# A change to a kernel

A Trainium2 kernel in Tile for eight cores. Each change is traced through the code before it is run; then its result is given, and at the end why.

## The inputs

From the reference program:

~~~python
D_MODEL = 2048
BATCH = 1
SEQ = 256
DEPTH = 1
CHUNK = 64
N_MEM = 256
POOL_WINDOWS = (2, 4, 8, 16)
POOL_GROUPS = len(POOL_WINDOWS)
POOL_WIDTH = D_MODEL
POOL_GROUP_DIM = POOL_WIDTH // POOL_GROUPS
SSD_EXPAND = 2
SSD_INNER = SSD_EXPAND * D_MODEL
SSD_HEAD_DIM = 64
SSD_HEADS = SSD_INNER // SSD_HEAD_DIM
SSD_GROUPS = 8
SSD_STATE = 128
SSD_CONV = 4
SSD_CONV_DIM = SSD_INNER + 2 * SSD_GROUPS * SSD_STATE
N_BRANCH = 2
IN_COLS = POOL_WIDTH + SSD_INNER + SSD_CONV_DIM + SSD_HEADS + N_BRANCH * D_MODEL
X_HEADS = 4
X_HEAD_DIM = 128
X_WIDTH = X_HEADS * X_HEAD_DIM
D_FF = 5632
EPS = 1e-6
kernel_name = "hybrid_pool_ssd_macaron_sandwich_block"
~~~

The reference program's inputs, by name, type and shape, before any split over the cores:

~~~text
x: bfloat16 [1, 256, 2048]
mem: bfloat16 [1, 256, 2048]
ffn1_pre_g: bfloat16 [1, 2048]
ffn1_w1: bfloat16 [1, 2048, 5632]
ffn1_w3: bfloat16 [1, 2048, 5632]
ffn1_w2: bfloat16 [1, 5632, 2048]
ffn1_post_g: bfloat16 [1, 2048]
mix_pre_g: bfloat16 [1, 2048]
w_in: bfloat16 [1, 2048, 16448]
b_gate: bfloat16 [1, 4096]
pool_w: bfloat16 [1, 4, 512, 512]
pool_scale: bfloat16 [1, 2048]
w_pool_out: bfloat16 [1, 2048, 2048]
conv_w: bfloat16 [1, 4, 6144]
conv_b: bfloat16 [1, 6144]
dt_bias: bfloat16 [1, 64]
a_log: bfloat16 [1, 64]
d_skip: bfloat16 [1, 64]
ssd_norm_g: bfloat16 [1, 4096]
w_ssd_out: bfloat16 [1, 4096, 2048]
w_mix_out: bfloat16 [1, 2048, 2048]
mix_post_g: bfloat16 [1, 2048]
xattn_pre_g: bfloat16 [1, 2048]
mem_norm_g: bfloat16 [1, 2048]
w_q: bfloat16 [1, 2048, 512]
w_k: bfloat16 [1, 2048, 512]
w_v: bfloat16 [1, 2048, 512]
w_xo: bfloat16 [1, 512, 2048]
xattn_post_g: bfloat16 [1, 2048]
ffn2_pre_g: bfloat16 [1, 2048]
ffn2_w1: bfloat16 [1, 2048, 5632]
ffn2_w3: bfloat16 [1, 2048, 5632]
ffn2_w2: bfloat16 [1, 5632, 2048]
ffn2_post_g: bfloat16 [1, 2048]
~~~

## The kernel

This version passes the check below. Parts that the changes do not touch are left out, as marked.

~~~python
import numpy as np
import ml_dtypes
import concourse.bass as bass
from concourse import mybir
BF = mybir.dt.bfloat16
F32 = mybir.dt.float32
H = mybir.dt.float16
I32 = mybir.dt.int32
ALU = mybir.AluOpType
ACT = mybir.ActivationFunctionType
AX = mybir.AxisListType
GROUPS = [list(range(8))]
ALL = ("core_a", "core_b", "hbm")
EPS = 1e-6
D = 2048
KT = 16
BIG = 8
NWT = 7
RSLAT = 3.8
AGLAT = 4.0
AG2LAT = 4.5
def input_shard_spec():
# ... lines 23 to 42 left out
def _consts():
    i = np.arange(128)
    ident = np.eye(128)
    upper = (i[:, None] <= i[None, :]).astype(np.float32)
    strict = (i[:, None] > i[None, :]).astype(np.float32)
    ones = np.ones((128, 128))
    sel = (i[:, None] % 16 == np.arange(16)[None, :]).astype(np.float32)
    eps = np.zeros((128, 128))
    eps[0] = np.float16(EPS * D)
    eps[1] = np.float16(EPS * D - eps[0, 0])
    q = np.arange(136)[None, :]
    fan = (((q - 7) % 8 == 0) & ((q - 7) // 8 == i[:, None] % 16)).astype(np.float32)
    seg = (i[None, :] % 8 == i[:, None]).astype(np.float32)
    blk = (i[:, None] // 8 == i[None, :] // 8) / D
    c = np.concatenate([ident, upper, strict, ones, ones / D, ones / 512.0, sel, eps, fan, seg, blk], axis=1)
    return c.astype(np.float16)
def _pool_table():
    t = np.arange(256)
    out = np.zeros((8, 128, 3, 128), np.float32)
    for pid in range(8):
        w = (2, 4, 8, 16)[pid // 2]
        lo = np.maximum(t + 1 - w, 0)
        cnt = (t + 1 - lo).astype(np.float32)
        s = np.arange(256)
        m = ((s[:, None] <= t[None, :]) & (s[:, None] >= lo[None, :])) / cnt[None, :]
        m = m - np.eye(256)
        out[pid, :, 0] = m[0:128, 0:128]
        out[pid, :, 1] = m[0:128, 128:256]
        out[pid, :, 2] = m[128:256, 128:256]
    return out.reshape(8 * 128, 3 * 128).astype(np.float16)
def kernel(tc, ins, outs):
    with tc.sbuf_pool(name="sb", bufs=1) as sb, tc.psum_pool(name="pp", bufs=8) as pp:
        Kernel(tc, ins, outs, sb, pp).build()
class Order:
    def __init__(self):
        self.now, self.tasks, self.events, self.pending = 0.0, [], {}, []
    def add(self, rank, gen):
        self.tasks.append([rank, gen, self.now, None])
    def fire(self, name, delay):
        self.pending.append((name, delay))
    def run(self):
        while self.tasks:
            def usable(t):
                return max(t[2], self.events.get(t[3], 1e9) if t[3] else 0.0)
# ... lines 87 to 106 left out
class Kernel:
    def __init__(self, tc, ins, outs, sb, pp):
        self.tc, self.nc, self.sb, self.pp = tc, tc.nc, sb, pp
        self.ins, self.outs = ins, outs
        self.loads, self.depth = [], 5
        self.wgs, self.w2s = [], []
    def ps(self, shape, dtype=F32, name="ps"):
        n = int(np.prod(shape[1:]))
        full = 512 if dtype == F32 else 1024
        t = self.pp.tile([128, full], dtype, name=name, tag="ps")
        v = t[0:shape[0], 0:n]
        if len(shape) == 3:
            v = v.rearrange("p (a b) -> p a b", a=shape[1])
        return v
    def big(self, name, dtype=H):
        return self.sb.tile([128, 2048], dtype, name=name, tag="big4", bufs=BIG)
    def wt(self, name):
        return self.sb.tile([128, 8320], BF, name=name, tag="wt", bufs=NWT)
    def t2k(self, name, dtype=F32):
        n = 512 if dtype == F32 else 1024
        return self.sb.tile([128, n], dtype, name=name, tag="t2k", bufs=5)
    def t1k(self, name, dtype=H):
        n = 256 if dtype == F32 else 512
        return self.sb.tile([128, n], dtype, name=name, tag="t1k", bufs=6)
    def mm(self, out, lhsT, rhs, start, stop, after=None):
        r = self.nc.tensor.matmul(out, lhsT, rhs, start=start, stop=stop, skip_group_check=True)
        if after is not None:
            self.tc.add_manual_dep(
                r.ins, after.ins.name,
                mybir.DependencyInfo(mybir.DependencyClass.NoSync, mybir.DependencyReason.DATA),
                reason="bank start first")
        return r
    def bias_mm(self, out, row):
        self.mm(out, self.biasR[:], self.ident[0:64, row:row + 1].to_broadcast([64, 128]), start=True, stop=False)
    def load(self, out, in_, depth=3):
        d = self.nc.sync.dma_start(out, in_)
        if len(self.loads) >= (self.depth or depth):
            self.tc.add_manual_dep(
                d.ins, self.loads[-(self.depth or depth)].ins.name,
                mybir.DependencyInfo(mybir.DependencyClass.Sync, mybir.DependencyReason.DATA),
                reason="bounded load backlog")
        self.loads.append(d)
        return d
    @staticmethod
    def bc(ap, axis, n):
        u = ap.unsqueeze(axis)
        shape = list(u.shape)
        shape[axis] = n
        return u.to_broadcast(shape)
    def send(self, pairs, stream, repeat=None, rearrange=None, sizes=None):
        tc = self.tc
        with tc.collective(replica_groups=GROUPS, shared_outs=[o for o, _ in pairs], sems=1, stream=stream) as cc:
            (r,) = cc.sems
            n = 0
            for o, i in pairs:
                n += cc.remote_dma_broadcast_einops(o, i, remote_sem=r, repeat=repeat, rearrange=rearrange, sizes=sizes)
            cc.wait_inc(r, n, acquire=[o for o, _ in pairs])
    def setup(self):
        nc, sb, ins = self.nc, self.sb, self.ins
        pg = nc.gpsimd.partition_id()
        ctab = nc.inline_tensor(_consts(), name="ctab")
        ptab = nc.inline_tensor(_pool_table(), name="ptab")
        c = sb.tile([128, 1304], H, name="cpack")
        nc.scalar.dma_start(c[:], ctab[:, :])
        self.ident, self.U, self.Mst = (c[:, i * 128:(i + 1) * 128] for i in range(3))
        self.mask = self.U
        self.ones, self.onesD, self.ones512 = (c[:, (3 + i) * 128:(4 + i) * 128] for i in range(3))
        self.sel = c[:, 768:784]
        self.epsM, self.fan, self.seg, self.blkH = c[:, 784:912], c[:, 912:1048], c[:, 1048:1176], c[:, 1176:1304]
        self.identB = sb.tile([128, 128], BF, name="identB")
        nc.vector.tensor_copy(self.identB[:], self.ident)
        self.selB = sb.tile([128, 16], BF, name="selB")
        nc.vector.tensor_copy(self.selB[:], self.sel)
        self.onesDB = sb.tile([128, 128], BF, name="onesDB")
        nc.vector.tensor_copy(self.onesDB[:], self.onesD)
        self.ones512B = sb.tile([128, 128], BF, name="ones512B")
        nc.vector.tensor_copy(self.ones512B[:], self.ones512)
        self.gT = sb.tile([128, 8, 16], F32, name="gT")
        names = ["ffn1_pre_g", "ffn1_post_g", "mix_pre_g", "mix_post_g", "xattn_pre_g", "xattn_post_g", "ffn2_pre_g", "ffn2_post_g"]
        self.g = {nme: self.gT[:, v, :] for v, nme in enumerate(names)}
        row0 = sb.tile([16, 128], BF, name="row0", tag="t256", bufs=3)
        nc.scalar.dma_start(row0[:], ins[names[0]][0, :].rearrange("(k p) -> k p", p=128))
        p0 = self.ps([128, 16], BF, "gps0")
        nc.tensor.transpose(p0, row0[:], self.identB[0:16, 0:16])
        nc.vector.tensor_copy(self.gT[:, 0, :], p0)
        rows = sb.tile([128, 128], BF, name="rows", tag="t256", bufs=3)
        for v, nme in enumerate(names):
            if v:
                nc.gpsimd.dma_start(rows[(v - 1) * 16:v * 16, :], ins[nme][0, :].rearrange("(k p) -> k p", p=128))
        rows2 = sb.tile([128, 128], BF, name="rows2", tag="t256", bufs=3)
        nc.gpsimd.memset(rows2[:], 0.0)
        memg = sb.tile([128, 16], BF, name="memg")
        nc.gpsimd.dma_start(memg[:], ins["mem_norm_g"][0, :].rearrange("(p k) -> p k", p=128))
        self.memg = sb.tile([128, 16], F32, name="memgf")
        cw = ins["conv_w"][0]
        for j in range(4):
            nc.gpsimd.dma_start(rows2[16 + j * 4:20 + j * 4, :],
                                cw[j:j + 1, bass.ds(pg * 512, 512)].rearrange("j (i p) -> (j i) p", p=128))
        nc.gpsimd.dma_start(rows2[32:36, :], cw[:, bass.ds(4096 + pg * 128, 128)])
        nc.gpsimd.dma_start(rows2[36:40, :], cw[:, bass.ds(5120 + pg * 128, 128)])
        nc.gpsimd.dma_start(rows2[40:44, :], ins["ssd_norm_g"][0, :].rearrange("(k p) -> k p", p=128))
        nc.gpsimd.dma_start(rows2[44:48, :], ins["pool_scale"][0, :].rearrange("(k p) -> k p", p=128))
        bt = sb.tile([64, 128], BF, name="biasR")
        nc.gpsimd.memset(bt[:], 0.0)
        cb, bg = ins["conv_b"], ins["b_gate"]
        for r, src in ((0, cb[:, bass.ds(pg * 512, 512)]), (4, cb[:, bass.ds(4096 + pg * 128, 128)]),
                       (5, cb[:, bass.ds(5120 + pg * 128, 128)]), (32, bg[:, bass.ds(pg * 256, 256)]),
                       (34, bg[:, bass.ds(2048 + pg * 256, 256)])):
            v = src.rearrange("a (i p) -> (a i) p", p=128)
            nc.gpsimd.dma_start(bt[r:r + v.shape[0], :], v)
        hv = sb.tile([128, 3, 8], BF, name="hv")
        for i, nme in enumerate(("dt_bias", "a_log", "d_skip")):
            nc.gpsimd.dma_start(hv[:, i, :], ins[nme][0, :].partition_broadcast(128))
        self.Mp = sb.tile([128, 3, 128], H, name="Mp")
        nc.gpsimd.dma_start(self.Mp[:].rearrange("p a b -> p (a b)"), ptab[bass.ds(pg * 128, 128), :])
        xo = sb.tile([32, 2048], BF, name="xo", tag="big4", bufs=BIG)
        for h in range(2):
            nc.gpsimd.dma_start(xo[h * 16:(h + 1) * 16, :], ins["x"][0, bass.ds(h * 128 + pg * 16, 16), :])
        self.memgb = memg
        rg = sb.tile([8, 256], BF, name="rg")
        nc.gpsimd.dma_start(rg[:], ins["ffn2_post_g"][0, :].rearrange("(s j) -> s j", s=8))
        self.rg = rg
        self.pre = rows, rows2, bt, hv, xo
    def setup2(self):
        nc, sb = self.nc, self.sb
        rows, rows2, bt, hv, xo = self.pre
        p1 = self.ps([128, 112], BF, "gps")
        nc.tensor.transpose(p1, rows[0:112, :], self.identB[0:112, 0:112])
        nc.vector.tensor_copy(self.gT[:, 1:8, :].rearrange("p a b -> p (a b)"), p1)
        self.vT = sb.tile([128, 48], F32, name="vT")
        p2 = self.ps([128, 128], BF, "gps2")
        nc.tensor.transpose(p2, rows2[:], self.identB[:])
        nc.vector.tensor_copy(self.vT[:], p2[:, 0:48])
        nc.vector.tensor_copy(self.memg[:], self.memgb[:])
        self.ng = self.vT[:, 40:44]
        self.pscale = self.vT[:, 44:48]
        for nme in ("ffn1_post_g",):
            nc.vector.tensor_scalar(self.g[nme], self.g[nme], 0.5, None, ALU.mult)
        nc.vector.tensor_scalar(bt[0:32, :], bt[0:32, :], 0.5, None, ALU.mult)
        self.biasR = bt
        self.dtb = hv[:, 0, :]
        self.negA = sb.tile([128, 8], F32, name="negA")
        nc.scalar.activation(self.negA[:], hv[:, 1, :], ACT.Exp)
        nc.vector.tensor_scalar(self.negA[:], self.negA[:], -1.0, None, ALU.mult)
        self.hD = sb.tile([128, 8], F32, name="hD")
        nc.vector.tensor_scalar(self.hD[:], hv[:, 2, :], 1.0, None, ALU.mult)
        self.diagD = sb.tile([128, 4, 128], BF, name="diagD")
        for i in range(4):
            for o in (0, 1):
                q = slice(o * 64, o * 64 + 64)
                nc.vector.tensor_scalar(self.diagD[q, i, :], self.identB[q, :], self.hD[q, 2 * i + o:2 * i + o + 1], None, ALU.mult)
        self.blk = sb.tile([128, 128], F32, name="blk")
        nc.vector.tensor_copy(self.blk[:], self.blkH)
        p4 = self.ps([128, 256], name="gSps")
        self.mm(p4, self.seg[0:8, :], self.rg[:], start=True, stop=True)
        self.gS = sb.tile([128, 256], BF, name="gS")
        nc.scalar.activation(self.gS[:], p4, ACT.Copy, scale=0.5)
        self.diag = sb.tile([128, 24, 128], BF, name="diag")
        for j in range(4):
            for i in range(6):
                col = 16 + j * 4 + i if i < 4 else (32 + j if i == 4 else 36 + j)
                nc.vector.tensor_scalar(self.diag[:, j * 6 + i, :], self.identB[:], self.vT[:, col:col + 1], 0.5, ALU.mult, ALU.mult)
        p3 = self.ps([128, 16, 32], BF, "xops")
        for k in range(KT):
            nc.tensor.transpose(p3[:, k, :], xo[:, k * 128:(k + 1) * 128], self.identB[0:32, 0:32])
        self.hT = []
        for h in range(2):
            t = sb.tile([128, 16, 16], F32, name=f"hT{h}")
            nc.vector.tensor_copy(t[:], p3[:, :, h * 16:(h + 1) * 16])
            self.hT.append(t)
    def row_stats(self, src, name):
        xt = src
        sq = self.big(name + "sq", BF)
        ss = self.sb.tile([128, 2], F32, name=name + "ss", tag="ss2", bufs=3)
        self.nc.scalar.activation(sq[:], xt, ACT.Square, accum_out=ss[:, 0:1])
        return ss
    def row_scale(self, src, ss, name):
        self.rsqrt_sum(ss[:, 1:2], ss[:, 0:1])
        xn = self.big(name + "n")
        self.nc.vector.tensor_scalar(xn[:], src, ss[:, 1:2], None, ALU.mult)
        return xn
    def row_flip(self, xn, dst, gain, name, cs=range(4), strided=False):
        nc = self.nc
        for c in cs:
            p = self.ps([128, 4, 128], H, name + "T")
            for k in range(4):
                kk = c * 4 + k
                nc.tensor.transpose(p[:, k, :], xn[:].rearrange("t (p k) -> t k p", k=16)[:, kk, :] if strided
                                    else xn[:, kk * 128:(kk + 1) * 128], self.ident)
            if c % 2 == 0:
                nc.vector.tensor_tensor(dst[:, c * 4:c * 4 + 4, :], p, self.bc(gain[:, c * 4:c * 4 + 4], 2, 128), ALU.mult)
            else:
                for k in range(4):
                    kk = c * 4 + k
                    nc.scalar.activation(dst[:, kk, :], p[:, k, :], ACT.Copy, scale=gain[:, kk:kk + 1])
    def load_w13(self, w1, w3, gs=(0, 1, 2)):
        if 0 in gs:
            self.wgs.append([])
        for g in gs:
            if g == 2:
                continue
            t = self.wt(f"wg{g}")[:, 0:8192].rearrange("p (k n) -> p k n", k=16)
            for k in range(0, 16, 4):
                for i, w in enumerate((w1, w3)):
                    self.load(t[:, k:k + 4, i * 256:(i + 1) * 256],
                              w[0, k * 128:(k + 4) * 128, g * 256:(g + 1) * 256].rearrange("(k p) n -> p k n", p=128))
            self.wgs[-1].append(t)
        if 2 not in gs:
            return
        t = self.wt("wg2")[:, 0:6144].rearrange("p (k n) -> p k n", k=16)
        for k in (slice(0, 4), slice(4, 8), slice(8, 12), slice(12, 16)):
            r1, r3 = (w[0].rearrange("(k p) n -> p k n", p=128)[:, k, :] for w in (w1, w3))
            self.load(t[:, k, 0:192], r1[:, :, 512:704])
            self.load(t[:, k, 192:384], r3[:, :, 512:704])
        self.wgs[-1].append(t)
    def load_w2(self, w2):
        ts = [self.wt(f"w2{i}")[:, 0:6144].rearrange("p (k n) -> p k n", k=3) for i in range(2)]
        for k in range(5):
            for c in (slice(0, 1024), slice(1024, 2048)):
                self.load(ts[k // 3][:, k % 3, c], w2[0, k * 128:(k + 1) * 128, c])
        self.load(ts[1][0:64, 2, :], w2[0, 640:704, :])
        self.w2s.append([ts[k // 3][:, k % 3, :] if k < 5 else ts[1][0:64, 2, :] for k in range(6)])
    def wcol(self, g, k, j, i=0):
        o = i * 256 + j * 128 if g < 2 else j * 128
        return self.wg[g][:, k, o:o + 128]
    def gate_pair(self, a, b, hid):
        nc = self.nc
        shape = list(a.shape)
        n = int(np.prod(shape[1:]))
        th = self.t1k("th", F32)[0:shape[0], 0:n]
        if len(shape) == 3:
            th = th.rearrange("p (a b) -> p a b", a=shape[1])
        nc.scalar.activation(th, a, ACT.Tanh, scale=0.5)
        nc.vector.scalar_tensor_tensor(th, th, 1.0, a, ALU.add, ALU.mult)
        nc.vector.scalar_tensor_tensor(hid, th, 0.5, b, ALU.mult, ALU.mult)
    def tail_pair(self, a, hid4, hid5):
        nc = self.nc
        n = a[0].shape[1]
        b = self.t1k("tb", F32)[:, 0:n]
        nc.scalar.activation(b[0:64, :], a[1][64:128, :], ACT.Copy)
        nc.scalar.activation(b[64:128, :], a[2][0:64, :], ACT.Copy)
        c = self.t1k("tc", F32)[0:64, 0:n]
        nc.scalar.activation(c, a[2][64:128, :], ACT.Copy)
        self.gate_pair(a[1][0:64, :], c, hid5)
        self.gate_pair(a[0], b, hid4)
    def up_both(self, xT, g):
        hid = self.hid1
        if g < 2:
            accs = [self.ps([128, 2, 256], name=f"acc{j}") for j in range(2)]
            first = [None, None]
            for k in range(KT):
                for j in range(2):
                    for i in range(2):
                        r = self.mm(accs[j][:, i, :], self.wcol(g, k, j, i), xT[:, k, :], start=(k == 0 and i == 0),
                                    stop=(k == KT - 1), after=first[j])
                        first[j] = first[j] or r
            for j in range(2):
                self.gate_pair(accs[j][:, 0, :], accs[j][:, 1, :], hid[:, g * 2 + j, :])
            return
        a = [self.ps([128, 256], name=f"acc{j}") for j in range(3)]
        for j in (1, 2, 0):
            for k in range(KT):
                self.mm(a[j], self.wcol(2, k, j), xT[:, k, :], start=(k == 0), stop=(k == KT - 1))
        self.tail_pair(a, hid[:, 4, :], hid[0:64, 5, :])
    def ffn_up(self, h, u):
        hid = self.hid2[:, :, h * 128:(h + 1) * 128]
        for g in range(3):
            acc = self.ps([128, 4, 128], name="acc")
            for o, j, i in ((0, 0, 0), (1, 0, 1), (2, 1, 0), (3, 1, 1)) if g < 2 else ((1, 1, 0), (2, 2, 0), (0, 0, 0)):
                for k in range(KT):
                    self.mm(acc[:, o, :], self.wcol(g, k, j, i), self.ush(u, k), start=(k == 0), stop=(k == KT - 1))
                    if k % 4 == 3:
                        yield 0.265, 0.0
            pr = acc.rearrange("p (a b) t -> p a b t", b=2)
            if g < 2:
                self.gate_pair(pr[:, :, 0, :], pr[:, :, 1, :], hid[:, g * 2:g * 2 + 2, :])
            else:
                self.tail_pair([acc[:, j, :] for j in range(3)], hid[:, 4, :], hid[0:64, 5, :])
    def down(self, h, lhs, ws, name, dtype=H, scale=1.0):
        f = self.big(name, dtype)
        n = len(ws)
        for cg in range(4):
            p = self.ps([128, 512], name=name + "ps")
            for k, w in enumerate(ws):
                q = w.shape[0]
                self.mm(p, lhs[0:q, k, :], w[:, cg * 512:(cg + 1) * 512], start=(k == 0), stop=(k == n - 1))
                if k % 2 and k < n - 1:
                    yield 0.54, 0.0
            if cg % 2 == 0:
                self.nc.vector.tensor_scalar(f[:, cg * 512:(cg + 1) * 512], p, scale, None, ALU.mult)
            else:
                self.nc.scalar.activation(f[:, cg * 512:(cg + 1) * 512], p, ACT.Copy, scale=scale)
            if cg < 3:
                yield 0.54, 0.0
        self.rv[h] = rv = self.big(f"rv{h}", dtype)
        self.send([(rv[:], f[:])], f"s{h}", rearrange="R (S t) f -> S (R t) f", sizes={"t": 16})
        self.order.fire(f"rs{h}", RSLAT)
        yield 0.54, 0.0
    @staticmethod
    def ush(u, k):
        return u[:].rearrange("p (r k t) -> p r k t", r=8, k=16)[:, :, k, :]
    def reduce_tokens(self, h, dtype=H):
        rv = self.rv[h]
        sel = self.sel if dtype == H else self.selB[:]
        p = self.ps([128, 16, 16], name="fT")
        for k in range(KT):
            self.mm(p[:, k, :], rv[:, k * 128:(k + 1) * 128], sel, start=True, stop=True)
        return p
    def add_eps(self, p):
        self.mm(p, self.epsM, self.onesD[:, 0:p.shape[-1]], start=False, stop=True)
    def meansq(self, sq):
        p = self.ps([128, 16], name="ssq")
        for k in range(KT):
            self.mm(p, self.onesDB[:], sq[:, k, :], start=(k == 0), stop=False)
        self.add_eps(p)
        return p
    def rsqrt(self, out, x):
        v = self.nc.vector
        n = int(np.prod(out.shape[1:]))
        q = self.sb.tile([128, 128], F32, name="nq", tag="nq", bufs=2)[0:out.shape[0], 0:n]
        t = self.sb.tile([128, 128], F32, name="nt", tag="nt", bufs=1)[0:out.shape[0], 0:n]
        v.tensor_scalar(out.bitcast(I32), x.bitcast(I32), -0.5, 1596263007.0, ALU.mult, ALU.add)
        v.tensor_tensor(q, out, out, ALU.mult)
        v.tensor_tensor(q, q, x, ALU.mult)
        v.tensor_scalar(t, q, 0.5828467011451721, -1.6297098398208618, ALU.mult, ALU.add)
        v.tensor_tensor(t, t, q, ALU.mult)
        v.scalar_tensor_tensor(out, t, 2.048787832260132, out, ALU.add, ALU.mult)
    def rsqrt_sum(self, out, ss):
        n = int(np.prod(out.shape[1:]))
        x = self.sb.tile([128, 4], F32, name="nx", tag="nx", bufs=2)[0:out.shape[0], 0:n]
        self.nc.vector.tensor_scalar(x, ss, 1.0 / D, EPS, ALU.mult, ALU.add)
        self.rsqrt(out, x)
    def rstd(self, p, eps, n=16):
        r = self.sb.tile([128, 16], F32, name="rstd", tag="rstd", bufs=4)
        self.rsqrt(r[:, 0:n], p)
        return r
    def bnd_tile(self, name, dtype=F32):
        return self.sb.tile([128, 16, 16], dtype, name=name, tag="bf" if dtype == F32 else "bb", bufs=3)
    def post_norm(self, p, h, gpost):
        nc = self.nc
        sq = self.bnd_tile("sq", BF)
        nc.scalar.activation(sq[:], p, ACT.Square)
        fg = self.bnd_tile("fg")
        nc.vector.tensor_tensor(fg[:], p, self.bc(gpost, 2, 16), ALU.mult)
        yield 0.42, 0.6
        r = self.rstd(self.meansq(sq), EPS)
        nc.vector.tensor_tensor(fg[:], fg[:], self.bc(r[:], 1, 16), ALU.mult)
        nc.vector.tensor_tensor(self.hT[h][:], self.hT[h][:], fg[:], ALU.add)
    def pre_norm(self, h, gpre, dtype=H):
        nc = self.nc
        sq = self.bnd_tile("sq2", BF)
        nc.scalar.activation(sq[:], self.hT[h][:], ACT.Square)
        hg = self.bnd_tile("hg")
        nc.vector.tensor_tensor(hg[:], self.hT[h][:], self.bc(gpre, 2, 16), ALU.mult)
        yield 0.42, 2.9
        r = self.rstd(self.meansq(sq), EPS)
        u = self.bnd_tile("u", dtype)
        nc.vector.tensor_tensor(u[:], hg[:], self.bc(r[:], 1, 16), ALU.mult)
        self.u[h] = u
    def gather_u(self, h, dtype=H):
        ua = self.big(f"ua{h}", dtype)
        self.send([(ua[:].rearrange("p (r k t) -> p r k t", r=8, k=16), self.u[h][:])], f"s{h}", repeat="R p k t -> S p R k t")
        self.us[h] = ua
        self.order.fire(f"u{h}", 2.2 + AGLAT)
    def chain1(self, h):
        yield f"rs{h}"
        p = self.reduce_tokens(h)
        yield from self.post_norm(p, h, self.g["ffn1_post_g"])
        yield from self.pre_norm(h, self.g["mix_pre_g"])
        self.gather_u(h)
        yield 0.42, 0.0
    def load_kv(self, part):
        ins = self.ins
        if part == 0:
            t = self.wt("kvw")
            self.memr = t[:, 4096:6144]
            self.load(self.memr, ins["mem"][0])
            self.wkv = [t[:, i * 2048:(i + 1) * 2048].rearrange("p (k n) -> p k n", k=16) for i in range(2)]
            return
        for i, nme in enumerate(("w_k", "w_v")):
            self.load(self.wkv[i], ins[nme][0].rearrange("(p k) n -> p k n", p=128))
    def memory_norm(self):
        self.mt = self.big("memT")
        ss = self.row_stats(self.memr, "mem")
        self.memn = self.row_scale(self.memr, ss, "mem")
    def memory_kv(self, part):
        nc, sb = self.nc, self.sb
        mv = self.mt[:].rearrange("p (k t) -> p k t", k=16)
        for c in () if part else range(2):
            self.row_flip(self.memn, mv, self.memg, "mem", (2 * c, 2 * c + 1), True)
            yield 0.55, 0.0
        if not part:
            return
        kv = sb.tile([128, 2, 128], H, name="kv")
        for i in range(2):
            wv = self.wkv[i]
            p = self.ps([128, 128], name="kvps")
            for k in range(KT):
                if i == 0:
                    self.mm(p, wv[:, k, :], mv[:, k, :], start=(k == 0), stop=(k == KT - 1))
                else:
                    self.mm(p, mv[:, k, :], wv[:, k, :], start=(k == 0), stop=(k == KT - 1))
                if k % 4 == 3:
                    yield 0.265, 0.0
            nc.vector.tensor_copy(kv[:, i, :], p)
        yield "u1"
        self.kva = sb.tile([128, 8, 2, 128], H, name="kva")
        self.send([(self.kva[:], kv[:])], "kv", repeat="R p a m -> S p R a m")
        yield 0.0, 0.0
    def load_win(self):
        ps = self.nc.sync.partition_id()
        rows = self.ins["w_in"][0].rearrange("(k p) n -> p k n", p=128)
        def view(t, n):
            return t[:, 0:16 * n].rearrange("p (k n) -> p k n", k=16)
        def part(t, o, base, n, step):
            for k in range(0, 16, step):
                self.load(t[:, k:k + step, o:o + n], rows[:, k:k + step, bass.ds(base + ps * n, n)])
        self.wbc = view(self.wt("wbc"), 520)
        part(self.wbc, 0, 10240, 128, 4)
        part(self.wbc, 128, 11264, 128, 4)
        self.wxs = view(self.wt("wxs"), 512)
        part(self.wxs, 0, 6144, 512, 2)
        part(self.wbc, 256, 0, 256, 4)
        part(self.wbc, 512, 12288, 8, 16)
        self.wz = view(self.wt("wz"), 512)
        part(self.wz, 0, 2048, 512, 2)
        self.wga = view(self.wt("wga"), 512)
        part(self.wga, 0, 12352, 256, 4)
        part(self.wga, 256, 14400, 256, 4)
    def load_mix(self):
        sb, ins = self.sb, self.ins
        self.pw = sb.tile([128, 2, 512], BF, name="pw")
# ... lines 539 to 541 left out
        ws = m2[:, 0:8192].rearrange("p (k n) -> p k n", k=32)
# ... lines 543 to 548 left out
        self.wp, self.ws = wp, ws
        self.wmix = [m1[:, 4096 + k * 2048:4096 + (k + 1) * 2048] for k in range(2)]
        for k in range(2):
            for c in (slice(0, 1024), slice(1024, 2048)):
                self.load(self.wmix[k][:, c], ins["w_mix_out"][0, k * 128:(k + 1) * 128, c])
    def silu(self, acc, dst, n, half):
        nc = self.nc
        th = self.t2k("th2")[:, 0:n * 128].rearrange("p (a b) -> p a b", a=n)
        nc.scalar.activation(th, acc, ACT.Tanh, scale=half)
        nc.vector.scalar_tensor_tensor(dst, th, 1.0, acc, ALU.add, ALU.mult)
    def cols(self, name, h, n, w, o, bias=None):
        u = self.us[h]
        p = self.ps([128, n, 128], name=name)
        self.acc[name] = p
        for i in range(n):
            if bias is not None:
                self.bias_mm(p[:, i, :], bias + i)
            for k in range(KT):
                self.mm(p[:, i, :], w[:, k, o + i * 128:o + (i + 1) * 128], self.ush(u, k),
                        start=(bias is None and k == 0), stop=(k == KT - 1))
                if k % 4 == 3 and (k < KT - 1 or i < n - 1):
                    yield 0.265, 0.0
    def proj(self, h):
        nc, sb, st, order = self.nc, self.sb, self.st[h], self.order
        u = self.us[h]
        xb = sb.tile([128, 6, 131], H, name=f"xb{h}", tag="xb", bufs=2)
# ... lines 575 to 591 left out
        pN = sb.tile([128, 256], H, name=f"pN{h}", tag="pN", bufs=2)
        dt = sb.tile([128, 6, 8], F32, name=f"dt{h}", tag="dt", bufs=2)
# ... lines 594 to 596 left out
        nc.scalar.activation(z, z, ACT.Exp, scale=-1.0)
# ... lines 598 to 616 left out
        ab = sb.tile([128, 8], H, name="ab", tag="ab", bufs=2)
# ... lines 618 to 632 left out
    def proj_gates(self, h):
        yield from self.cols("gt", h, 4, self.wga, 0, bias=32)
        tg = self.t2k("tg")
        self.nc.scalar.activation(tg[:], self.acc["gt"].rearrange("p a b -> p (a b)"), ACT.Tanh, scale=0.5)
        self.st[h]["tg"] = tg
        self.order.fire(f"g{h}", 1.0)
        yield 0.265, 0.0
    def pool(self, h):
        nc, st = self.nc, self.st
# ... lines 642 to 650 left out
        pT = self.sb.tile([128, 2, 128], H, name="pT", tag="pT", bufs=1)
# ... lines 652 to 667 left out
    def ssd(self, h):
        nc, sb, st = self.nc, self.sb, self.st
        s = st[h]
        sT = sb.tile([128, 6, 128], H, name=f"sT{h}", tag="sT", bufs=2)
        s["sT"] = sT
        s["w"] = []
        def conv(i0, n):
            cv = self.ps([128, n, 128], name="cv")
            for i in range(n):
                c = i0 + i
                self.bias_mm(cv[:, i, :], c)
                for j in range(4):
                    self.mm(cv[:, i, :], self.diag[:, j * 6 + c, :], s["xb"][:, c, j:j + 128], start=False, stop=(j == 3))
                if i < n - 1:
                    yield 0.33, 0.0
            self.silu(cv, sT[:, i0:i0 + n, :], n, 1.0)
        def decay(srcs, cb, name):
            e = self.t2k(name, H)
            ev = e[:].rearrange("p (a b) -> p a b", a=8)
            for b in range(2):
                p = self.ps([128, 4, 128], name=name + "ps")
                for n, (l, rr) in enumerate(srcs(b)):
                    self.mm(p, l, rr, start=(n == 0), stop=(n == len(srcs(b)) - 1))
                nc.scalar.activation(ev[:, b * 4:(b + 1) * 4, :], p, ACT.Exp)
            nc.vector.tensor_tensor(ev, ev, self.bc(cb, 1, 8), ALU.mult)
            return ev
# ... lines 694 to 698 left out
        cbm = sb.tile([128, 128], H, name="cbm", tag="t256", bufs=3)
        nc.vector.tensor_tensor(cbm[:], p, self.mask, ALU.mult)
        if h == 1:
            p = self.ps([128, 128], name="cb2")
            self.mm(p, st[0]["sT"][:, 4, :], sT[:, 5, :], start=True, stop=True)
            cb2 = sb.tile([128, 128], H, name="cb2s", tag="t256", bufs=3)
# ... lines 705 to 722 left out
        X = sb.tile([128, 512], H, name=f"X{h}", tag="X", bufs=2)
# ... lines 724 to 727 left out
        first = None
# ... lines 729 to 731 left out
        for n, (src, wv) in enumerate(s["w"]):
            X = st[src]["X"]
# ... lines 734 to 741 left out
        sq = self.t1k("ysq", BF)
# ... lines 743 to 748 left out
        rs = sb.tile([128, 128], F32, name="yrs", tag="yrs", bufs=1)
# ... lines 750 to 761 left out
    def mix_out(self, h):
        nc, sb, st = self.nc, self.sb, self.st
# ... lines 764 to 783 left out
        m = sb.tile([128, 2, 128], H, name="m", tag="m", bufs=1)
# ... lines 785 to 799 left out
    def load_xattn(self):
        ins = self.ins
        self.wq = self.wt("wq")[:, 0:8192].rearrange("p (k n) -> p k n", k=16)
        v = ins["w_q"][0].rearrange("(k p) n -> p k n", p=128)
        for c in range(0, 16, 2):
            self.load(self.wq[:, c:c + 2, :], v[:, c:c + 2, :])
        t = self.wt("wxo")
        self.wxo = [t[:, hd * 2048:(hd + 1) * 2048] for hd in range(4)]
        for hd in range(4):
            for c in (slice(0, 1024), slice(1024, 2048)):
                self.load(self.wxo[hd][:, c], ins["w_xo"][0, hd * 128:(hd + 1) * 128, c])
    def chain2(self, h):
        nc, sb = self.nc, self.sb
# ... lines 813 to 823 left out
        qT = sb.tile([128, 4, 32], H, name="qT", tag="qT", bufs=1)
# ... lines 825 to 831 left out
        st = sb.tile([128, 4], F32, name="sst", tag="sst", bufs=2)
        scale = 1.0 / float(np.sqrt(128.0))
# ... lines 834 to 838 left out
        pr = sb.tile([128, 256], H, name="pr", tag="pr", bufs=1)
# ... lines 840 to 844 left out
        pT = sb.tile([128, 2, 128], H, name="prTs", tag="prT", bufs=1)
# ... lines 846 to 851 left out
        oT = sb.tile([128, 4, 16], H, name="oT", tag="oT", bufs=1)
# ... lines 853 to 859 left out
        yield from self.post_norm(ap, h, self.g["xattn_post_g"])
        yield from self.pre_norm(h, self.g["ffn2_pre_g"], BF)
        self.gather_u(h, BF)
        self.order.fire(f"v{h}", 2.2 + AGLAT)
        yield 0.42, 0.0
    def seg_rows(self, h):
        nc, sb = self.nc, self.sb
        yield f"v{h}"
        hz = self.big(f"hz{h}")
        nc.gpsimd.memset(hz[:], 0.0)
        hv = hz[:].rearrange("p (k t s) -> p k t s", k=16, s=8)
        for g in range(8):
            nc.vector.tensor_copy(hv[:, 2 * g:2 * g + 2, :, g], self.hT[h][:, 2 * g:2 * g + 2, :])
        yield 0.0, 5.0
        p = self.ps([128, 256], name="hS")
        for c in range(2):
            for g in range(8):
                k = 2 * g + c
                self.mm(p[:, c * 128:(c + 1) * 128], hz[:, k * 128:(k + 1) * 128], self.ident, start=(g == 0), stop=(g == 7))
            yield 0.53, 0.0
        hS = sb.tile([128, 256], H, name=f"hS{h}", tag="hS", bufs=2)
# ... lines 881 to 884 left out
    def chain3(self, h):
        nc, sb = self.nc, self.sb
# ... lines 887 to 893 left out
        ss = sb.tile([128, 2], F32, name="fss", tag="ss2", bufs=3)
        sq = self.t1k("fsq", BF)
        nc.scalar.activation(sq[:, 0:256], p, ACT.Square, accum_out=ss[:, 0:1])
        yield 1.06, 0.8 + 2.0 * (1 - h)
        q = self.ps([128, 1], name="fms")
        self.mm(q, self.blk[:], ss[:, 0:1], start=True, stop=False)
        self.add_eps(q)
        r = self.sb.tile([128, 16], F32, name="rstd", tag="rstd", bufs=4)
        self.rsqrt(r[:, 0:1], q)
        t = self.t1k("ft", F32)
        nc.vector.scalar_tensor_tensor(t[:], p, r[:, 0:1], self.gS[:], ALU.mult, ALU.mult)
        o = self.t1k("fo", BF)
        nc.vector.tensor_tensor(o[:, 0:256], t[:], self.hS[h][:], ALU.add)
        oa = self.big(f"oa{h}", BF)
        self.send([(oa[:].rearrange("p (r f) -> p r f", r=8), o[:, 0:256])], f"s{h}", repeat="R p f -> S p R f")
        nc.sync.dma_start(self.outs[0][0, h * 128:(h + 1) * 128, :].rearrange("(r t) (s j) -> (t s) r j", r=8, s=8),
                          oa[:].rearrange("p (r f) -> p r f", r=8))
        yield 0.1, 0.0
    def build(self):
        E = mybir.EngineType
        self.hS, self.st, self.us, self.u, self.rv, self.acc = [None] * 2, [{}, {}], [None] * 2, [None] * 2, [None] * 2, {}
        self.order = Order()
        with self.tc.manual_schedule(engines={E.PE, E.Activation, E.DVE}):
            self.order.add(9, self.main())
            for h in range(2):
                self.order.add(h, self.chain1(h))
                self.order.add(2 + 2 * h, self.ssd(h))
                self.order.add(3 + 2 * h, self.pool(h))
                self.order.add(6 + h, self.mixer_tail(h))
                self.order.add(h, self.chain2(h))
                self.order.add(h, self.chain3(h))
                self.order.add(8.5, self.seg_rows(h))
            self.order.run()
    def mixer_tail(self, h):
        yield from self.mix_out(h)
        self.order.fire(f"m{h}", 0.0)
        yield 0.0, 0.0
    def main(self):
        ins = self.ins
        xs = self.wt("xs")
        xTt = xs[:, 0:4096].bitcast(H).rearrange("p (k t) -> p k t", k=16)
        xr = [xs[:, 4096 + h * 2048:4096 + (h + 1) * 2048] for h in range(2)]
        for h in range(2):
            self.nc.sync.dma_start(xr[h], ins["x"][0, h * 128:(h + 1) * 128, :])
        warm = self.big("warm", BF)
        self.nc.vector.memset(warm[:, 0:512], 0.0)
        wp = self.ps([128, 512], name="warmps")
        for _ in range(14):
            self.mm(wp, warm[:, 0:128], warm[:, 0:512], start=True, stop=True)
        self.setup()
        g = self.g
        nc = self.nc
        ss = self.sb.tile([128, 6], F32, name="xss")
        sq = self.big("xsq", BF)
        nc.scalar.activation(sq[:], xr[0], ACT.Square, accum_out=ss[:, 0:1])
        sq2 = self.big("xsq2", BF)
        nc.vector.scalar_tensor_tensor(sq2[:, 0:1024], xr[1][:, 0:1024], 1.0, xr[1][:, 0:1024], ALU.mult, ALU.mult,
                                       accum_out=ss[:, 1:2])
        nc.scalar.activation(sq2[:, 1024:2048], xr[1][:, 1024:2048], ACT.Square, accum_out=ss[:, 2:3])
        nc.vector.tensor_tensor(ss[:, 1:2], ss[:, 1:2], ss[:, 2:3], ALU.add)
        self.rsqrt_sum(ss[:, 4:6], ss[:, 0:2])
        xn = []
        for h in range(2):
            xn.append(self.big(f"xn{h}"))
            nc.vector.tensor_scalar(xn[h][:], xr[h], ss[:, 4 + h:5 + h], None, ALU.mult)
        for c in range(4):
            for h in range(2):
                self.row_flip(xn[h], xTt[:, :, h * 128:(h + 1) * 128], g["ffn1_pre_g"], f"x{h}", (c,))
        self.load_w13(ins["ffn1_w1"], ins["ffn1_w3"])
        self.load_kv(0)
        self.load_w2(ins["ffn1_w2"])
        self.depth = None
        self.load_kv(1)
        self.load_win()
        self.load_mix()
        self.load_w13(ins["ffn2_w1"], ins["ffn2_w3"], (0,))
        self.load_xattn()
        self.hid1 = self.sb.tile([128, 6, 256], H, name="hid", tag="hid", bufs=1)
        self.wg = self.wgs[0]
        self.up_both(xTt, 0)
        self.up_both(xTt, 1)
        self.setup2()
        self.memory_norm()
        self.up_both(xTt, 2)
        yield 25.0, 1.0
        self.w2 = self.w2s[0]
        for h in range(2):
            yield from self.down(h, self.hid1[:, :, h * 128:(h + 1) * 128], self.w2, f"f{h}")
        yield from self.memory_kv(0)
        self.order.add(8, self.memory_kv(1))
        self.load_w13(ins["ffn2_w1"], ins["ffn2_w3"], (1, 2))
        self.load_w2(ins["ffn2_w2"])
        for h in range(2):
            yield f"u{h}"
            yield from self.proj(h)
            yield from self.proj_gates(h)
        self.wg, self.w2 = self.wgs[1], self.w2s[1]
        self.hid2 = self.sb.tile([128, 6, 256], BF, name="hid2", tag="hid", bufs=1)
        for h in range(2):
            yield f"v{h}"
            yield from self.ffn_up(h, self.us[h])
            yield 0.0, 1.0
            yield from self.down(h, self.hid2[:, :, h * 128:(h + 1) * 128], self.w2, f"f{h}", BF)
            self.order.fire(f"f{h}", 0.0)
            yield 0.0, 0.0
~~~

## The check

Each version is built for the chip and then run in the instruction-level simulator with its race detector on. The run must end, and the outputs must be finite and agree with the reference within bounds. A version can fail by a data race, a semaphore race, a deadlock, NaN or inf, wrong values, a read of memory that it has not written, or a refusal by the build. The simulator fills memory that was never written with NaN and refuses most reads of bytes that still belong to an earlier tile. Tile gives a tile its slot at its first write; tiles of one tag take their slots in the order in which the code first writes them, while other ready work may be reordered; a deadlock over slots is found when the kernel is built.

## Change 1, to the kernel above

~~~diff
--- before.py
+++ after.py
@@ -167,7 +167,7 @@
         ctab = nc.inline_tensor(_consts(), name="ctab")
         ptab = nc.inline_tensor(_pool_table(), name="ptab")
         c = sb.tile([128, 1304], H, name="cpack")
-        nc.scalar.dma_start(c[:], ctab[:, :])
+        nc.sync.dma_start(c[:], ctab[:, :])
         self.ident, self.U, self.Mst = (c[:, i * 128:(i + 1) * 128] for i in range(3))
         self.mask = self.U
         self.ones, self.onesD, self.ones512 = (c[:, (3 + i) * 128:(4 + i) * 128] for i in range(3))
@@ -240,6 +240,21 @@
         nc.vector.tensor_copy(self.memg[:], self.memgb[:])
         self.ng = self.vT[:, 40:44]
         self.pscale = self.vT[:, 44:48]
+        p4 = self.ps([128, 256], name="gSps")
+        self.mm(p4, self.seg[0:8, :], self.rg[:], start=True, stop=True)
+        self.gS = sb.tile([128, 256], BF, name="gS")
+        nc.scalar.activation(self.gS[:], p4, ACT.Copy, scale=0.5)
+        p3 = self.ps([128, 16, 32], BF, "xops")
+        for k in range(KT):
+            nc.tensor.transpose(p3[:, k, :], xo[:, k * 128:(k + 1) * 128], self.identB[0:32, 0:32])
+        self.hT = []
+        for h in range(2):
+            t = sb.tile([128, 16, 16], F32, name=f"hT{h}")
+            nc.vector.tensor_copy(t[:], p3[:, :, h * 16:(h + 1) * 16])
+            self.hT.append(t)
+    def setup3(self):
+        nc, sb = self.nc, self.sb
+        rows, rows2, bt, hv, xo = self.pre
         for nme in ("ffn1_post_g",):
             nc.vector.tensor_scalar(self.g[nme], self.g[nme], 0.5, None, ALU.mult)
         nc.vector.tensor_scalar(bt[0:32, :], bt[0:32, :], 0.5, None, ALU.mult)
@@ -257,23 +272,11 @@
                 nc.vector.tensor_scalar(self.diagD[q, i, :], self.identB[q, :], self.hD[q, 2 * i + o:2 * i + o + 1], None, ALU.mult)
         self.blk = sb.tile([128, 128], F32, name="blk")
         nc.vector.tensor_copy(self.blk[:], self.blkH)
-        p4 = self.ps([128, 256], name="gSps")
-        self.mm(p4, self.seg[0:8, :], self.rg[:], start=True, stop=True)
-        self.gS = sb.tile([128, 256], BF, name="gS")
-        nc.scalar.activation(self.gS[:], p4, ACT.Copy, scale=0.5)
         self.diag = sb.tile([128, 24, 128], BF, name="diag")
         for j in range(4):
             for i in range(6):
                 col = 16 + j * 4 + i if i < 4 else (32 + j if i == 4 else 36 + j)
                 nc.vector.tensor_scalar(self.diag[:, j * 6 + i, :], self.identB[:], self.vT[:, col:col + 1], 0.5, ALU.mult, ALU.mult)
-        p3 = self.ps([128, 16, 32], BF, "xops")
-        for k in range(KT):
-            nc.tensor.transpose(p3[:, k, :], xo[:, k * 128:(k + 1) * 128], self.identB[0:32, 0:32])
-        self.hT = []
-        for h in range(2):
-            t = sb.tile([128, 16, 16], F32, name=f"hT{h}")
-            nc.vector.tensor_copy(t[:], p3[:, :, h * 16:(h + 1) * 16])
-            self.hT.append(t)
     def row_stats(self, src, name):
         xt = src
         sq = self.big(name + "sq", BF)
@@ -299,6 +302,21 @@
                 for k in range(4):
                     kk = c * 4 + k
                     nc.scalar.activation(dst[:, kk, :], p[:, k, :], ACT.Copy, scale=gain[:, kk:kk + 1])
+    def load_w13_rows(self, w1, w3):
+        step = 1
+        self.wgs.append([])
+        for g in range(3):
+            t = self.wt(f"wg{g}")[:, 0:7744].rearrange("p (q n) -> p q n", n=704)
+            self.wgs[-1].append(t)
+            qs = range(11 * g, min(11 * g + 11, 32))
+            ks = [[q // 2 for q in qs if q % 2 == i] for i in range(2)]
+            runs = []
+            for i, w in enumerate((w1, w3)):
+                runs += [(ks[i][c:c + step], i, w) for c in range(0, len(ks[i]), step)]
+            for kk, i, w in sorted(runs, key=lambda r: (r[0][0], r[1])):
+                q = 2 * kk[0] + i - 11 * g
+                self.load(t[:, q:q + 2 * len(kk) - 1:2, :],
+                          w[0, kk[0] * 128:(kk[-1] + 1) * 128, :].rearrange("(k p) n -> p k n", p=128))
     def load_w13(self, w1, w3, gs=(0, 1, 2)):
         if 0 in gs:
             self.wgs.append([])
@@ -329,6 +347,9 @@
     def wcol(self, g, k, j, i=0):
         o = i * 256 + j * 128 if g < 2 else j * 128
         return self.wg[g][:, k, o:o + 128]
+    def wrow(self, k, i):
+        q = 2 * k + i
+        return self.wg[q // 11], q % 11
     def gate_pair(self, a, b, hid):
         nc = self.nc
         shape = list(a.shape)
@@ -349,25 +370,47 @@
         nc.scalar.activation(c, a[2][64:128, :], ACT.Copy)
         self.gate_pair(a[1][0:64, :], c, hid5)
         self.gate_pair(a[0], b, hid4)
-    def up_both(self, xT, g):
+    def up_both(self, xT, ks, accs, firsts, js=range(11), gate=False):
+        def one(k, j):
+            st, sp = k == 0, k == KT - 1
+            if j < 10:
+                t, q = self.wrow(k, j // 5)
+                r = self.mm(accs[j % 5][:, j // 5, :], t[:, q, j % 5 * 128:j % 5 * 128 + 128], xT[:, k, :],
+                            st and j < 5, sp, firsts[j % 5])
+                firsts[j % 5] = firsts[j % 5] or r
+                return
+            (t, q), (t3, q3) = self.wrow(k, 0), self.wrow(k, 1)
+            for h in range(2):
+                x = xT[:, k, h * 128:(h + 1) * 128]
+                if t is t3:
+                    o = accs[5][:, h, 0:128].rearrange("p (a b) -> p a b", a=2)
+                    r = self.mm(o, x, t[:, q:q + 2, 640:704], st and h == 0, sp, firsts[5])
+                    firsts[5] = firsts[5] or r
+                else:
+                    self.mm(accs[5][:, h, 0:64], x, t[:, q, 640:704], False, sp, firsts[5])
+                    self.mm(accs[5][:, h, 64:128], x, t3[:, q3, 640:704], False, sp, firsts[5])
+        if not gate:
+            for k in ks:
+                for b in range(5):
+                    one(k, b)
+                    one(k, b + 5)
+                one(k, 10)
+            return
         hid = self.hid1
-        if g < 2:
-            accs = [self.ps([128, 2, 256], name=f"acc{j}") for j in range(2)]
-            first = [None, None]
-            for k in range(KT):
-                for j in range(2):
-                    for i in range(2):
-                        r = self.mm(accs[j][:, i, :], self.wcol(g, k, j, i), xT[:, k, :], start=(k == 0 and i == 0),
-                                    stop=(k == KT - 1), after=first[j])
-                        first[j] = first[j] or r
-            for j in range(2):
-                self.gate_pair(accs[j][:, 0, :], accs[j][:, 1, :], hid[:, g * 2 + j, :])
-            return
-        a = [self.ps([128, 256], name=f"acc{j}") for j in range(3)]
-        for j in (1, 2, 0):
-            for k in range(KT):
-                self.mm(a[j], self.wcol(2, k, j), xT[:, k, :], start=(k == 0), stop=(k == KT - 1))
-        self.tail_pair(a, hid[:, 4, :], hid[0:64, 5, :])
+        for b in (5, 0, 1, 2, 3, 4):
+            for j in ((b, b + 5) if b < 5 else (10,)):
+                for k in ks:
+                    one(k, j)
+            if b < 5:
+                self.gate_pair(accs[b][:, 0, :], accs[b][:, 1, :], hid[:, b, :])
+                if b == 1:
+                    p = self.ps([64, 2, 128], H, "hid5T")
+                    for h in range(2):
+                        self.nc.tensor.transpose(p[:, h, :], h5[:, h * 64:(h + 1) * 64], self.ident)
+                    self.nc.vector.tensor_copy(hid[0:64, 5, :], p.rearrange("p a b -> p (a b)"))
+            else:
+                h5 = self.sb.tile([128, 128], H, name="h5", tag="t256", bufs=3)
+                self.gate_pair(accs[5][:, :, 0:64], accs[5][:, :, 64:128], h5[:].rearrange("p (a b) -> p a b", a=2))
     def ffn_up(self, h, u):
         hid = self.hid2[:, :, h * 128:(h + 1) * 128]
         for g in range(3):
@@ -387,10 +430,11 @@
         n = len(ws)
         for cg in range(4):
             p = self.ps([128, 512], name=name + "ps")
-            for k, w in enumerate(ws):
+            for m, k in enumerate((0, 1, 2, 3, 5, 4) if n == 6 else range(n)):
+                w = ws[k]
                 q = w.shape[0]
-                self.mm(p, lhs[0:q, k, :], w[:, cg * 512:(cg + 1) * 512], start=(k == 0), stop=(k == n - 1))
-                if k % 2 and k < n - 1:
+                self.mm(p, lhs[0:q, k, :], w[:, cg * 512:(cg + 1) * 512], start=(m == 0), stop=(m == n - 1))
+                if m % 2 and m < n - 1:
                     yield 0.54, 0.0
             if cg % 2 == 0:
                 self.nc.vector.tensor_scalar(f[:, cg * 512:(cg + 1) * 512], p, scale, None, ALU.mult)
@@ -933,35 +977,44 @@
         xs = self.wt("xs")
         xTt = xs[:, 0:4096].bitcast(H).rearrange("p (k t) -> p k t", k=16)
         xr = [xs[:, 4096 + h * 2048:4096 + (h + 1) * 2048] for h in range(2)]
-        for h in range(2):
-            self.nc.sync.dma_start(xr[h], ins["x"][0, h * 128:(h + 1) * 128, :])
+        self.nc.sync.dma_start(xr[0], ins["x"][0, 0:128, :])
+        self.nc.scalar.dma_start(xr[1], ins["x"][0, 128:256, :])
         warm = self.big("warm", BF)
         self.nc.vector.memset(warm[:, 0:512], 0.0)
         wp = self.ps([128, 512], name="warmps")
-        for _ in range(14):
+        for _ in range(24):
             self.mm(wp, warm[:, 0:128], warm[:, 0:512], start=True, stop=True)
         self.setup()
         g = self.g
         nc = self.nc
         ss = self.sb.tile([128, 6], F32, name="xss")
-        sq = self.big("xsq", BF)
-        nc.scalar.activation(sq[:], xr[0], ACT.Square, accum_out=ss[:, 0:1])
-        sq2 = self.big("xsq2", BF)
-        nc.vector.scalar_tensor_tensor(sq2[:, 0:1024], xr[1][:, 0:1024], 1.0, xr[1][:, 0:1024], ALU.mult, ALU.mult,
-                                       accum_out=ss[:, 1:2])
-        nc.scalar.activation(sq2[:, 1024:2048], xr[1][:, 1024:2048], ACT.Square, accum_out=ss[:, 2:3])
-        nc.vector.tensor_tensor(ss[:, 1:2], ss[:, 1:2], ss[:, 2:3], ALU.add)
+        sq = [self.big(f"xsq{h}", BF) for h in range(2)]
+        for h in range(2):
+            nc.scalar.activation(sq[h][:, 0:1024], xr[h][:, 0:1024], ACT.Square, accum_out=ss[:, h:h + 1])
+            nc.vector.scalar_tensor_tensor(sq[h][:, 1024:2048], xr[h][:, 1024:2048], 1.0, xr[h][:, 1024:2048], ALU.mult,
+                                           ALU.mult, accum_out=ss[:, 2 + h:3 + h])
+        nc.vector.tensor_tensor(ss[:, 0:2], ss[:, 0:2], ss[:, 2:4], ALU.add)
         self.rsqrt_sum(ss[:, 4:6], ss[:, 0:2])
-        xn = []
+        dg = []
         for h in range(2):
-            xn.append(self.big(f"xn{h}"))
-            nc.vector.tensor_scalar(xn[h][:], xr[h], ss[:, 4 + h:5 + h], None, ALU.mult)
+            dg.append(self.sb.tile([128, 128], H, name=f"dg{h}", tag="t256", bufs=3))
+            nc.vector.tensor_scalar(dg[h][:], self.ident, ss[:, 4 + h:5 + h], None, ALU.mult)
+        gain = g["ffn1_pre_g"]
         for c in range(4):
             for h in range(2):
-                self.row_flip(xn[h], xTt[:, :, h * 128:(h + 1) * 128], g["ffn1_pre_g"], f"x{h}", (c,))
-        self.load_w13(ins["ffn1_w1"], ins["ffn1_w3"])
+                p = self.ps([128, 4, 128], name=f"x{h}T")
+                for k in range(4):
+                    self.mm(p[:, k, :], xr[h][:, (c * 4 + k) * 128:(c * 4 + k + 1) * 128], dg[h][:], start=True, stop=True)
+                dst = xTt[:, :, h * 128:(h + 1) * 128]
+                if h == 0:
+                    nc.vector.tensor_tensor(dst[:, c * 4:c * 4 + 4, :], p, self.bc(gain[:, c * 4:c * 4 + 4], 2, 128), ALU.mult)
+                else:
+                    for k in range(4):
+                        kk = c * 4 + k
+                        nc.scalar.activation(dst[:, kk, :], p[:, k, :], ACT.Copy, scale=gain[:, kk:kk + 1])
+        self.load_w13_rows(ins["ffn1_w1"], ins["ffn1_w3"])
+        self.load_w2(ins["ffn1_w2"])
         self.load_kv(0)
-        self.load_w2(ins["ffn1_w2"])
         self.depth = None
         self.load_kv(1)
         self.load_win()
@@ -970,16 +1023,20 @@
         self.load_xattn()
         self.hid1 = self.sb.tile([128, 6, 256], H, name="hid", tag="hid", bufs=1)
         self.wg = self.wgs[0]
-        self.up_both(xTt, 0)
-        self.up_both(xTt, 1)
+        accs = [self.ps([128, 2, 256], name=f"acc{b}") for b in range(6)]
+        firsts = [None] * 6
+        self.up_both(xTt, range(0, 11), accs, firsts)
         self.setup2()
-        self.memory_norm()
-        self.up_both(xTt, 2)
+        self.up_both(xTt, range(11, 12), accs, firsts)
+        self.up_both(xTt, range(12, 16), accs, firsts, gate=True)
         yield 25.0, 1.0
         self.w2 = self.w2s[0]
-        for h in range(2):
-            yield from self.down(h, self.hid1[:, :, h * 128:(h + 1) * 128], self.w2, f"f{h}")
+        hid = self.hid1
+        yield from self.down(0, hid[:, :, 0:128], self.w2, "f0")
+        self.setup3()
+        self.memory_norm()
         yield from self.memory_kv(0)
+        yield from self.down(1, hid[:, :, 128:256], self.w2, "f1")
         self.order.add(8, self.memory_kv(1))
         self.load_w13(ins["ffn2_w1"], ins["ffn2_w3"], (1, 2))
         self.load_w2(ins["ffn2_w2"])
~~~

### Trace

1. The hunks in order, without judgement.
 - setup: the constant table `c` loads from the sync queue instead of scalar.
 - setup2/setup3: `gSps`, `xops` and `hT` move up; the bias, `negA`, `diagD`, `blk` and `diag` work goes to `setup3`.
 - `load_w13_rows`, `wrow`: three "wt" tiles seen as 11 rows of 704 columns.
 - `up_both`: six accumulators `accs`, tag "ps", over k; a new `h5` in tag "t256", and `hid5T` in PSUM.
 - `down`: segment order 0,1,2,3,5,4.
 - main: `xr[1]` loads from scalar; 24 warm matmuls; split squares; `xn` is gone, `dg0` and `dg1` (tag "t256", bufs=3) scale and transpose by matmul; `load_w2` precedes `load_kv(0)`; setup3 and the memory work move between the two downs.

2. Constant load. `nc.sync.dma_start(c[:], ctab[:, :])` writes the same 1304 columns. Readers such as `identB` depend on the tile, and Tile generates that wait. No reader moves ahead of it.

3. Row loads. For g=0, qs is 0..10, so w1 rows are k=0..5 and w3 rows k=0..4; q = 2k+i-0 covers 0..10. For g=1, qs is 11..21; k=5, i=1 gives 10+1-11 = 0, and the last, k=10, i=1, gives 10. For g=2, qs is 22..31, q from 0 to 9. With step=1 the slice is `q:q+1:2`, one row, matching a source of [128, 1, 704]. 11*704 = 7744, inside 8320. `wrow(k, i)` uses the same q//11 and q%11. The rows read are the rows written.

4. Accumulators. At k=0, b=0, j=0 starts accs[0][:, 0, :]; j=5 then writes accs[0][:, 1, :] without start. By the Trainium skill's PSUM page the start clears the bits over the whole bank, so j=5 overwrites on its first trip and adds after. The manual dependency on `firsts` keeps the starter first. For j=10 at k=0, q=0 and 1 share a tile, so h=0 starts and h=1 overwrites cleared columns. At k=5, q=10 is in wg0 and q=11 in wg1: two 64-column matmuls without start land on columns 0..63 and 64..127, already begun. k=15 uses rows 8 and 9 of wg2 and stops. The sums are right.

5. The remainder segment. `accs[5][:, :, 0:64]` and `64:128` are gate and up for [token, half, feature]; `h5` is [128, 128], each half transposes to [64, 128], and `hid5T` is [64, 2, 128] fp16, copied flat to [64, 256]. Shapes agree. `h5` is written at b=5 and read at b=1, later in the same call.

6. PSUM slots. Six accs leave two of eight slots. setup2 needs `gps`, `gps2`, `gSps` and `xops`, each read by a copy before its slot goes round; none waits on a later acc. At b=1 accs[5] and accs[0] have been read, so `hid5T` finds room.

7. "wt" slots: xs, wg0, wg1, wg2, w20, w21, kvw make seven. The next, wbc, takes one freed when wg0 has been read through k=5. `memory_norm` reads kvw after `down(0)`, and no earlier PE work needs a tile behind it. No cycle appears here.

8. Is `ffn1_post_g` halved in time? `down(0)` fires rs0 with delay 3.8; main resumes after its 0.54 yield and calls `setup3` at once. chain1 waits on "rs0". The run body is partly left out, so the picking rule is not shown in full; the delays favour main. `hT` is ready from setup2.

9. Tag "t256". Which tiles share its three slots, and who lets them go? First writes in code order: `row0` (scalar DMA), `rows` (gpsimd DMAs), `rows2` (`nc.gpsimd.memset(rows2[:], 0.0)`), then `dg0`, `dg1`, later `h5`, and in `ssd` `cbm` and `cb2s`. All carry bufs=3.
 - `row0`: last read is `nc.tensor.transpose(p0, row0[:], ...)` in setup, so its slot frees early.
 - `rows`: read by `nc.tensor.transpose(p1, rows[0:112, :], ...)`, in setup2.
 - `rows2`: read by `nc.tensor.transpose(p2, rows2[:], ...)`, also in setup2.
 `dg0` therefore takes the slot of `row0`. `dg1` is the fifth tile with one slot held by `dg0`, one by `rows`, one by `rows2`.

10. Can any of those three free before `dg1` is needed? The flip loop is c outer, h inner. PE trips: c=0,h=0 reads `dg0`; c=0,h=1 reads `dg1`; c=1,h=0 reads `dg0` again; the last read of `dg0` is c=3,h=0. The release of `dg0` thus lies behind a PE matmul that needs `dg1`. The releases of `rows` and `rows2` lie behind setup2, which main calls after `up_both(xTt, range(0, 11), ...)`, whose rhs `xT[:, k, :]` includes columns 128..255 written from the h=1 matmuls. PE, Activation and DVE are under `manual_schedule`, so their order follows the code.

11. Could reordering save it, if setup2's transposes ran early? `gps` and `gps2` carry tag "ps", and first writes of one tag follow code order: they come after x1T and the six accs. The first write of x1T is the c=0,h=1 matmul, which waits for `dg1`. So even then `dg1` waits on `rows`, `rows` on the setup2 transpose, that on x1T, and x1T on `dg1`. The cycle is closed on printed lines.

12. Did the passing code avoid this? It put `xn` in "big4" with eight slots, so by then only row0, rows and rows2 had taken slots in "t256". The count of three fitted then; the two `dg` tiles are what exceed it.

13. Remaining places. `down` starts at m=0 and stops at m=5, with k=5 limited to 64 rows by `lhs[0:q, k, :]`; each segment enters once. The `dg` product, xr^T times a diagonal, gives the scaled transpose in one 512-column fp32 bank; each start affects bits, not neighbouring data. `ss` columns 0..3 are all written before the sum, and 4..5 by the rsqrt. "big4" loses two tiles, so it has more room.

14. Weighing: the values, loads and PSUM sums close. The one fault is the three-slot tag asked for four live tiles: `rows`, `rows2`, `dg0` and `dg1`. It holds on every schedule and is met when slots are assigned at build, before any simulation. The forecast is a deadlock over slots.

Verdict before the run: it deadlocks (chance of passing: 4 in 100).

### Result

The version deadlocked.

~~~text
concourse.bass_interp.DeadlockException: Deadlock detected!
Tile dg1_211 (needed by I-212, InstTensorScalarPtr from kernel.py::1001) is waiting for a slot of tag 't256' of pool 'sb' (bufs=3); all of that tag's slots are held by dg0_209, rows2_160, rows_152.
Tile wbc_327 (needed by I-328, InstDMACopy from kernel.py::142) is waiting for a slot of tag 'wt' of pool 'sb' (bufs=7); all of that tag's slots are held by kvw_321, w20_308, w21_309, wg0_273, wg1_285, wg2_297, xs_104.
If the tiles on a line above must be live at the same time, raise bufs= for their tag or give some of them another tag.
Core 0, ins I-218, InstTensorTensor from kernel.py::1010 deadlocked waiting for instruction I-212, InstTensorScalarPtr from kernel.py::1001 to start in instruction I-218
Core 0, ins I-220, InstMatmult from kernel.py::132 deadlocked waiting for instruction I-212, InstTensorScalarPtr from kernel.py::1001 to complete in instruction I-220
Core 0, ins I-221, InstMatmult from kernel.py::132 deadlocked waiting for instruction I-212, InstTensorScalarPtr from kernel.py::1001 to complete in instruction I-221
Core 0, ins I-221, InstMatmult from kernel.py::132 deadlocked waiting for instruction I-220, InstMatmult from kernel.py::132 to start in instruction I-221
Core 0, ins I-222, InstMatmult from kernel.py::132 deadlocked waiting for instruction I-221, InstMatmult from kernel.py::132 to start in instruction I-222
Core 0, ins I-223, InstMatmult from kernel.py::132 deadlocked waiting for instruction I-220,
~~~

## Trying a fix

Steps 9 to 11 found this fault. The message's `dg1_211` is the fourth live tile of `t256`, behind `dg0_209`, `rows2_160` and `rows_152`. The matmuls I-220 and I-221 stall behind I-212, and `wbc_327` is likely only a consequence. A repair can house both diagonals elsewhere; `t1k` is idle then.

~~~diff
--- before.py
+++ after.py
@@ -998,6 +998,6 @@
         dg = []
         for h in range(2):
-            dg.append(self.sb.tile([128, 128], H, name=f"dg{h}", tag="t256", bufs=3))
-            nc.vector.tensor_scalar(dg[h][:], self.ident, ss[:, 4 + h:5 + h], None, ALU.mult)
+            dg.append(self.t1k(f"dg{h}"))
+            nc.vector.tensor_scalar(dg[h][:, 0:128], self.ident, ss[:, 4 + h:5 + h], None, ALU.mult)
         gain = g["ffn1_pre_g"]
         for c in range(4):
@@ -1005,5 +1005,5 @@
                 p = self.ps([128, 4, 128], name=f"x{h}T")
                 for k in range(4):
-                    self.mm(p[:, k, :], xr[h][:, (c * 4 + k) * 128:(c * 4 + k + 1) * 128], dg[h][:], start=True, stop=True)
+                    self.mm(p[:, k, :], xr[h][:, (c * 4 + k) * 128:(c * 4 + k + 1) * 128], dg[h][:, 0:128], start=True, stop=True)
                 dst = xTt[:, :, h * 128:(h + 1) * 128]
                 if h == 0:
~~~

`dg0` and `dg1` take two of six `t1k` slots, which are free until the first `gate_pair`, and their last readers precede it on PE. `t256` then holds `row0`, `rows` and `rows2`, and `h5` follows setup2. No SBUF is added, and only the 128 written columns are read. The remaining risk is a fault that the deadlock hid, in the moved setup work, the shared PSUM banks or the later weight slots; the printed lines show none. Chance of passing: 84 in 100.

The patched version passed the check.

The pass confirms that both diagonals fit in `t1k` and that no hidden fault shows; the patched version was not run on a chip. The patch cures the slot cycle and gives up no part of the change, only two `t1k` slots for a while. "their last readers precede it on PE" is inexact: `gate_pair` issues Activation and DVE work; those readers precede the matmuls whose sums it reads.

## Why change 1 failed

A tile takes its slot at its first write, and a slot comes free only after the last use of the tile in it. The first half is the rule that the check's description gives; the second is how Tile releases a tile. A tag is therefore too small when all its slots are held and every holder's last reader stands behind work that needs the waiting tile. Before the change the scaled rows lay in "big4", so the flip read no tile of "t256"; it only needed the gain made from `row0`, which already had its slot.

On a chip. The build stops while the instructions are being ordered, so no program exists and nothing reaches a chip.

The trace in hindsight. Steps 9 to 11 decided it and hold.

Step 9 calls `dg1` the fifth tile as a count of first writes, not of live tiles, and as such it is right.

Step 13 holds: each flip output fits one 512-column fp32 bank, and "big4" loses two tiles, `xn0` and `xn1`.

Step 8 rested on the partly left-out `run` body and said so; the first result left it open, as the build stopped first. The pass of the patched version shows no failure from that order that the check sees, nor one from what steps 3 to 7 went through.

To carry over. When a new tile joins a small shared tag, list the last reader of every tile already in it; here two were read only in `setup2`, behind the work that needed the new tile.
